# A change to a kernel

A Trainium2 kernel in raw Bass. Each change is traced through the code before it is run; then its result is given, and at the end why.

## The inputs

From the reference program:

~~~python
D_MODEL = 1024
BATCH = 1
SEQ = 256
DEPTH = 2
GRID_W = 64
CTX_LEN = 256
CHUNK = 128
Q_BLOCK = 128
ROPE_THETA = 10000.0
EPS = 1e-6
A_GROUPS = 4
A_GROUP_DIM = 128
A_WIDTH = A_GROUPS * A_GROUP_DIM
B_HEADS = 4
B_KV_HEADS = 2
B_HEAD_DIM = 128
B_Q_WIDTH = B_HEADS * B_HEAD_DIM
B_KV_WIDTH = B_KV_HEADS * B_HEAD_DIM
AB_IN_WIDTH = 2 * A_WIDTH + B_Q_WIDTH + 2 * B_KV_WIDTH
AB_OUT_WIDTH = A_WIDTH + B_Q_WIDTH
C_HEADS = 8
C_Q_RANK = 384
C_KV_RANK = 256
C_NOPE = 128
C_ROPE = 64
C_V = 128
D_FF = 2816
N_EXPERTS = 8
TOP_K = 2
D_FF_EXPERT = 3584
kernel_name = 'hybrid_gmlp_gqa_mla_moe_diffusion_trunk'
_drawn_inputs = setup_inputs
def setup_inputs(seed: int = 0) -> dict:
    key = jax.random.key(seed)
    keys = iter(jax.random.split(key, 40))
    f32 = jnp.float32
    def normal(shape, scale):
        return jax.random.normal(next(keys), shape, f32) * scale
    def gain(shape):
        return 1.0 + normal(shape, 0.02)
    ne = (DEPTH + 1) // 2
    no = DEPTH // 2
    return {
        'x': normal((BATCH, SEQ, D_MODEL), 1.0),
        'c': normal((BATCH, D_MODEL), 1.0),
        'ctx': normal((BATCH, CTX_LEN, D_MODEL), 1.0),
        'c_ctx': normal((D_MODEL,), 1.0),
        'ada_w': normal((DEPTH, D_MODEL, 6 * D_MODEL), 0.5 * D_MODEL ** -0.5),
        'ada_b': normal((DEPTH, 6 * D_MODEL), 0.02),
        'g_pre_mix': gain((DEPTH, D_MODEL)),
        'g_post_mix': gain((DEPTH, D_MODEL)),
        'g_pre_ffn': gain((DEPTH, D_MODEL)),
        'g_post_ffn': gain((DEPTH, D_MODEL)),
        'ab_w_in': normal((ne, D_MODEL, AB_IN_WIDTH), D_MODEL ** -0.5),
        'a_norm_g': gain((ne, A_WIDTH)),
        'a_ws': normal((ne, A_GROUPS, CHUNK, CHUNK), CHUNK ** -0.5),
        'a_bs': normal((ne, A_GROUPS, CHUNK), 0.02),
        'b_qnorm_g': gain((ne, B_HEAD_DIM)),
        'b_knorm_g': gain((ne, B_HEAD_DIM)),
        'ab_w_out': normal((ne, AB_OUT_WIDTH, D_MODEL), AB_OUT_WIDTH ** -0.5),
        'ffn_w_in': normal((ne, D_MODEL, 2 * D_FF), D_MODEL ** -0.5),
        'ffn_w_out': normal((ne, D_FF, D_MODEL), D_FF ** -0.5),
        'mla_w_dq': normal((no, D_MODEL, C_Q_RANK), D_MODEL ** -0.5),
        'mla_qnorm_g': gain((no, C_Q_RANK)),
        'mla_w_uq': normal((no, C_Q_RANK, C_HEADS * (C_NOPE + C_ROPE)), C_Q_RANK ** -0.5),
        'mla_w_dkv': normal((no, D_MODEL, C_KV_RANK + C_ROPE), D_MODEL ** -0.5),
        'mla_kvnorm_g': gain((no, C_KV_RANK)),
        'mla_w_ukv': normal((no, C_KV_RANK, C_HEADS * (C_NOPE + C_V)), C_KV_RANK ** -0.5),
        'mla_w_o': normal((no, C_HEADS * C_V, D_MODEL), (C_HEADS * C_V) ** -0.5),
        'moe_router': normal((no, D_MODEL, N_EXPERTS), D_MODEL ** -0.5),
        'moe_w_in': normal((no, N_EXPERTS, D_MODEL, 2 * D_FF_EXPERT), D_MODEL ** -0.5),
        'moe_w_out': normal((no, N_EXPERTS, D_FF_EXPERT, D_MODEL), D_FF_EXPERT ** -0.5),
    }
def setup_inputs(seed=0):
    import zlib
    import numpy as np
    out = dict(_drawn_inputs(seed))
    spreads = {}
    factors = {'g_pre_mix': 2.855,
     'g_post_mix': 2.866,
     'g_post_ffn': 5.996,
     'a_norm_g': 3.491,
     'a_bs': 3.044,
     'b_qnorm_g': 8.0,
     'b_knorm_g': 7.067,
     'mla_qnorm_g': 6.852,
     'mla_kvnorm_g': 3.679}
    for name, (base, spread) in spreads.items():
        noise = np.random.default_rng([zlib.crc32(name.encode()), seed]).standard_normal(out[name].shape)
        drawn = base * np.exp(spread * noise) if base else spread * noise
        out[name] = jnp.asarray(drawn.astype(out[name].dtype))
    for name, factor in factors.items():
        out[name] = (out[name] * factor).astype(out[name].dtype)
    return out
~~~

## The kernel

This version passes the check below. Parts that the changes do not touch are left out, as marked.

~~~python
from contextlib import ExitStack
import numpy as np
import concourse.bass as bass
from concourse import mybir
ALU = mybir.AluOpType
ACT = mybir.ActivationFunctionType
AXX = mybir.AxisListType.X
F32 = mybir.dt.float32
F32R = mybir.dt.float32r
BF16 = mybir.dt.bfloat16
I32 = mybir.dt.int32
U32 = mybir.dt.uint32
# ... lines 13 to 19 left out
LB = SEQ // P
# ... lines 21 to 26 left out
NE = 8
D_FFE = 3584
UNIT = 2048
RAW = 6
SPL = 3
FCH = 512
NCH = D_FFE // FCH
TOP = 2
NLATE = 4
VISIT = NCH * 6
KIND = "HLHLHLXL"
RANK = [None, 6, 1, 5, 2, 4, 0, 3]
LEAST = 3
FULLS = [sum(kind in "HX" for kind in KIND[:v]) for v in range(NE + 1)]
LIGHTS = [sum(kind in "XL" for kind in KIND[:v]) for v in range(NE + 1)]
# ... lines 42 to 46 left out
N_MLA = N_FOUT + 11
N_MOE = N_MLA + 13
# ... lines 49 to 52 left out
ADA_DONE = [f for f in range(20) if sum(ADA_AFTER[:f + 1]) % 8 == 0]
RAW_M = [u for u, kind in enumerate(ORDER) if kind == "m"]
RAW_A = [u for u, kind in enumerate(ORDER) if kind == "a"]
assert len(RAW_M) == N_MOE and len(RAW_A) == N_ADA
C_ID, C_TRI, C_IOTA = 0, 128, 256
C_CB, C_SB = 512, 768
C_CC, C_SC = 1024, 1152
C_EPS, C_I8 = 1280, 1281
C_D8 = 1289
C_IOL = 1298
C_ST = {"L": 1426, "X": 1490}
C_N = 1522
def constants():
    k = np.zeros((P, C_N), np.float32)
    k[:, C_ID:C_ID + P] = np.eye(P)
    k[:, C_TRI:C_TRI + P] = np.triu(np.ones((P, P)), 1)
    k[:, C_IOTA:C_IOTA + P] = np.arange(P)
    k[:, C_IOTA + P:C_IOTA + 2 * P] = P + np.arange(P) % GROUP["X"]
    k[:, C_IOL:C_IOL + P] = np.arange(P) % GROUP["L"]
    for kind, g in GROUP.items():
        k[:, C_ST[kind]:C_ST[kind] + g] = np.tile(np.eye(g), (P // g, 1))
    tok = np.arange(SEQ)
    row, col = (tok // GRID_W).astype(np.float32), (tok % GRID_W).astype(np.float32)
    for width, c0, s0 in ((HD, C_CB, C_SB), (CROPE, C_CC, C_SC)):
        nf = width // 4
        inv = np.float32(10000.0) ** (-np.arange(nf, dtype=np.float32) / np.float32(nf))
        ang = np.stack([row[:, None] * inv, col[:, None] * inv], axis=1).astype(np.float32)
        ang = np.broadcast_to(ang[:, :, None, :], (SEQ, 2, 2, nf))
        sign = np.array([-1.0, 1.0], np.float32)[None, None, :, None]
        for b in range(LB):
            t = slice(b * P, b * P + P)
            k[:, c0 + b * width:c0 + (b + 1) * width] = np.cos(ang[t]).reshape(P, width)
            k[:, s0 + b * width:s0 + (b + 1) * width] = (np.sin(ang[t]) * sign).reshape(P, width)
    k[:, C_EPS] = EPS
    k[:, C_I8:C_I8 + NE] = np.arange(NE)
    k[:, C_D8:C_D8 + NE] = NE - np.arange(NE)
    return k
def trunk(nc, x, c, ctx, c_ctx, ada_w, ada_b, g_pre_mix, g_post_mix, g_pre_ffn, g_post_ffn,
          ab_w_in, a_norm_g, a_ws, a_bs, b_qnorm_g, b_knorm_g, ab_w_out, ffn_w_in, ffn_w_out,
          mla_w_dq, mla_qnorm_g, mla_w_uq, mla_w_dkv, mla_kvnorm_g, mla_w_ukv, mla_w_o,
          moe_router, moe_w_in, moe_w_out, consts, out):
    es = ExitStack()
    with es:
        def sb(name, shape, dt=F32):
            return es.enter_context(nc.sbuf_tensor(name, shape, dt))
        def sem(name):
            return es.enter_context(nc.semaphore(name))
        raw = [sb(f"raw{i}", [P, UNIT]) for i in range(RAW)]
        high = [sb(f"high{i}", [P, UNIT], F32R) for i in range(SPL)]
        low = [sb(f"low{i}", [P, UNIT], F32R) for i in range(SPL)]
        X = sb("X", [P, NB, D])
        ah = sb("ah", [P, KD * NTOK], F32R)
        al = sb("al", [P, KD * NTOK], F32R)
        tmp = sb("tmp", [P, 2 * 512])
        K = sb("K", [P, C_N])
        mixc = sb("mixc", [P, 1280])
        vec = sb("vec", [P, 192])
        modall = sb("modall", [P, 96, 2])
        gcol = sb("gcol", [P, 32])
        grow = sb("grow", [32, P])
        scol = sb("scol", [P, 2, 2, KD, 2])
        sc = sb("sc", [P, 168])
        act2 = sb("act2", [P, KD, 32])
        late = sb("late", [P, 3, NE], I32)
        work = sb("work", [P, 11 * 1024])
        PS = es.enter_context(nc.psum_tensor("PS", [P, 8, 512], F32))
        gg_dram = nc.dram_tensor("gg_scratch", [6, D], F32).ap()
        ident = K[:, C_ID:C_ID + P]
        xn = work[:, 0:LB * D].rearrange("p (b d) -> p b d", b=LB)
        raw_loaded = [sem(f"raw_loaded{i}") for i in range(RAW)]
        high_made = sem("high_made")
        low_made = [sem(f"low_made{i}") for i in range(SPL)]
        unit_used = sem("unit_used")
        ada_used = sem("ada_used")
        def slot(n):
            return RAW_M[n] if n < N_MOE else n + N_ADA
        def raw_free(sp, u, it=0):
            if u < RAW:
                return
            if u - RAW < len(ORDER) and ORDER[u - RAW] == "a":
# ... lines 133 to 140 stand in the diff
            u = slot(n)
            raw_free(sp, u)
            sp.dma_start(place(u, src), src).then_inc(raw_loaded[u % RAW], 16)
        def expert_unit(sp, v, idx, src):
            u = slot(N_MOE + VISIT * v + idx)
            pv, pi = (v, idx - RAW) if idx >= RAW else (v - 1, VISIT + idx - RAW)
            if pv < 0:
                raw_free(sp, u)
# ... lines 149 to 155 stand in the diff
        def late_unit(sp, idx, ir, ih, src):
            u = slot(N_MOE + idx)
# ... lines 158 to 164 stand in the diff
            layer, g, k = a // 24, a // 8 % 3, a % 8
            raw_free(sp, u)
            sp.dma_start(raw[u % RAW][:, :], ada_w[layer, k * P:(k + 1) * P, g * UNIT:(g + 1) * UNIT]).then_inc(raw_loaded[u % RAW], 16)
        def split_high(act, n, it=(0, 0), width=UNIT):
            u = slot(n)
            act.wait_ge(raw_loaded[u % RAW], 16 * (u // RAW + 1) + it[0] * 16)
            if n >= SPL:
# ... lines 172 to 178 stand in the diff
                              high[n % SPL][:, c0:c1].bitcast(F32), ALU.subtract).then_inc(low_made[n % SPL], 1)
        def vector_low(dve, n, it=0, width=UNIT):
            split_low(dve, n, it, 0 if makers(n) == 1 else width // 2, width)
# ... lines 182 to 189 stand in the diff
            pe.matmul(o, sh, mh, start=start, stop=False)
            pe.matmul(o, sh, ml, start=False, stop=False)
            return pe.matmul(o, sl, mh, start=False, stop=stop)
        ahk = ah[:, :].rearrange("p (k t) -> p k t", k=KD)
        alk = al[:, :].rearrange("p (k t) -> p k t", k=KD)
        modv = modall[:, :, :].rearrange("p (l a k) s -> p l a k s", l=2, a=6)
        modc = modv.rearrange("p l (w t) k s -> p l w t k s", w=2)
        rows = [work[:, 8192:8704], mixc[:, 0:512]]
        U = work[:, 4096:6144].rearrange("p (b n) -> p b n", b=NB)
        V = work[:, 6144:8192].rearrange("p (b n) -> p b n", b=NB)
        Q = work[:, 0:2048].rearrange("p (b n) -> p b n", b=NB)
        KV = work[:, 2048:4096].rearrange("p (b n) -> p b n", b=NB)
        qT = work[:, 8192:10240].rearrange("p (h t) -> p h t", h=4)
        kT = work[:, 10240:11264].rearrange("p (h t) -> p h t", h=2)
        HID = work[:, 0:22 * 512].rearrange("p (f t) -> p f t", f=22)
        knT = work[:, 4096:8192].rearrange("p (h t) -> p h t", h=8)
        qnT = work[:, 8192:10240].rearrange("p (h t) -> p h t", h=8)
        krT = work[:, 10240:10752]
        V1 = work[:, 0:4096].rearrange("p (b n) -> p b n", b=NB)
        cqn = work[:, 0:768].rearrange("p (b n) -> p b n", b=2)
        ckvn = work[:, 768:1792].rearrange("p (b n) -> p b n", b=NB)
        kr2 = work[:, 1792:2304].rearrange("p (b n) -> p b n", b=NB)
        qrt = work[:, 2304:3328].rearrange("p (b n) -> p b n", b=2)
        rot = work[:, 4096:5120]
        GG = work[:, 4096:6144].rearrange("p (a n) -> p a n", a=2)
        ACC = work[:, 2048:4096].rearrange("p (b n) -> p b n", b=2)
        GGm = work[:, 4096:5120]
        sg = work[:, 5120:6144].rearrange("p (a n) -> p a n", a=2)
        hh = work[:, 6144:7168].rearrange("p (a n) -> p a n", a=2)
        yg = work[:, 7168:8192]
        SEL = work[:, 8192:8448].rearrange("p (b n) -> p b n", b=2)
        SELT = work[:, 8448:8704]
        RT = work[:, 8704:8768].rearrange("p (k n) -> p k n", k=KD)
        RTh, RTl = (t[:, 256:320].rearrange("p (k n) -> p k n", k=KD) for t in (ah, al))
        lT = work[0:NE, 5120:5376]
        rs = work[:, 8768:9024]
        tab = work[:, 9024:9024 + 8 * NE].rearrange("p (t b e) -> p t b e", t=4, b=LB)
        zero16 = work[:, 9216:9472].bitcast(BF16)
        lx = work[:, 9472:9984]
        lg, lu = X[:, 2, 0:512], X[:, 2, 512:1024]
        lsg, lh = X[:, 3, 0:256], X[:, 3, 256:512]
        lyg = mixc[:, 0:512]
        LSEL = mixc[:, 512:768].rearrange("p (b n) -> p b n", b=2)
        LSELT = mixc[:, 768:1024]
        anb, qgb, kgb = mixc[:, 0:512], mixc[:, 512:640], mixc[:, 640:768]
        g_post = [vec[:, 57 + 16 * w:73 + 16 * w].rearrange("p (l k) -> p l k", l=2) for w in range(2)]
        wsT = mixc[:, 768:1280].rearrange("p (g i) -> p g i", g=4)
        XC = X[:, 2:4, :].rearrange("p b d -> p (b d)")
        sgf = tmp[:, :].rearrange("p (a n) -> p a n", a=2)
        fh = ah[:, 0:2048].rearrange("p (a t) -> p a t", a=4)
        fl = al[:, 0:2048].rearrange("p (a t) -> p a t", a=4)
        cqh, cql = (t[:, 0:768].rearrange("p (k t) -> p k t", k=3) for t in (ah, al))
        ckh, ckl = (t[:, 768:1792].rearrange("p (k t) -> p k t", k=2) for t in (ah, al))
        och, ocl = (t[:, 2048:4096].rearrange("p (k t) -> p k t", k=8) for t in (ah, al))
        xgh, xgl = (t[:, 0:1024].rearrange("p (k t) -> p k t", k=KD) for t in (ah, al))
        hth, htl = (t[:, 1024:2048].rearrange("p (a t) -> p a t", a=2) for t in (ah, al))
        s = {}
        for name in """consts_loaded pack_loaded x_loaded mixc_loaded gg_loaded gg_stored
                rt_loaded rt_high rt_ready lt_copied logits_turned out_stored
                pack_turned vec_ready act_zeroed act_ready rows_copied cols_turned cols_taken cols_ready
                gate_cols gate_turned gate_rows ws_turned ws_ready dve_step
                gelu_made q_copied kv_copied gn_ms gn_root vn_ready mix_done gated cat_turned
                cat_high cat_low qk_turned qk_ready qn_ready kn_ready
                g_done u_done silu_made hid_made fd_high fd_ready
                c_copied c_turned c_scaled c_high c_ready kr_ready kr_turned kr_copied
                qr_done qr_copied qr_ready qr_turned qr_moved qn_done qn_moved kv_done kv_moved
                logits_done route1 route_exp mask_made pos_done route_ready
                sel_made gathered selt_done xg_scaled xg_high xg_ready selt_copied
                esilu_made h_made ht_done ht_high ht_ready y_gated scattered acc_made
                light_used lx_gathered lx_ready lg_copied lu_copied lsum_done lsilu_made lh_made
                resid_done resid_pool y_scaled y_done squared mean_made root_made""".split():
            s[name] = sem(name)
        PRE = [(NB, 0, 0), (NB, 0, 1), (NB, 1, 0), (LB, 1, 1)]
        pre = {n: sem(f"pre_{n}") for n in "diag turned scaled act_scaled high low pool_low".split()}
        DIAGS = [sum(p[0] for p in PRE[:i + 1]) for i in range(4)]
        RES = [(NB, 0), (NB, 2), (LB, 4), (LB, 5)]
        NORMS = [0, 2 * NB, 4 * NB, 4 * NB + 2 * LB]
        att = [{n: sem(f"att{i}_{n}") for n in "scored bias exp p turned pt o high low".split()} for i in range(2)]
        SS, MS, RSTD = 0, 4, 8
        YSS, YMS, YRSTD = 80, 84, 88
# ... lines 270 to 311 left out
        def low_ready(eng, i, k):
            eng.wait_ge(pre["pool_low" if k % 2 else "low"], KD // 2 * i + k // 2 + 1)
        def pre_low(eng, i, k):
# ... lines 315 to 317 left out
            eng.tensor_tensor(alk[:, k, 0:nb * P], SCR[k % 4][:, 0:nb * P],
                              ahk[:, k, 0:nb * P].bitcast(F32), ALU.subtract).then_inc(m["pool_low" if k % 2 else "low"], 1)
# ... lines 320 to 554 left out
        def ranked_expert(eng, r):
            return eng.value_load(late[0:1, 2, r:r + 1], min_val=0, max_val=NE - 1)
        def counts(v, h, i=0):
            return v * NCH + i * 2, h * NCH + i * 2
        def late_expert(eng, j):
            return (eng.value_load(late[0:1, 0, bass.ds(j, 1)], min_val=0, max_val=NE),
                    eng.value_load(late[0:1, 1, bass.ds(j, 1)], min_val=0, max_val=NE - 1))
        U0 = N_MOE
        UC = N_MOE + 4
        block = es.enter_context(nc.Block())
        @block.sync
        def _(sp):
# ... lines 567 to 584 left out
            abin_unit(0, 1)
            for a in range(12, 16):
                load_ada(sp, a)
            for kh in range(2):
                abin_unit(1, kh)
                for a in range(4):
                    load_ada(sp, 16 + 4 * kh + a)
            for ch in (2, 3):
                for kh in range(2):
                    abin_unit(ch, kh)
            for j in range(4):
                load_unit(sp, N_ABOUT + j, about[:, 2 * j:2 * j + 2, :])
            a = 24
            for j in range(11):
                for gu in range(2):
                    load_unit(sp, N_FIN + 2 * j + gu, fin[:, :, gu * D_FF + j * 256:gu * D_FF + (j + 1) * 256])
                for _ in range(ADA_AFTER[2 * j] + ADA_AFTER[2 * j + 1]):
                    load_ada(sp, a)
                    a += 1
            for j in range(11):
                load_unit(sp, N_FOUT + j, fout[:, 2 * j:2 * j + 2, :])
            for j in range(13):
                load_unit(sp, N_MLA + j, mla_src(j))
            def visit(v, e):
                wi, wo_ = rows_of(moe_w_in[0, e]), rows_of(moe_w_out[0, e])
                def up(idx, ch):
                    for j in range(4):
                        expert_unit(sp, v, idx + j, wi[:, 4 * (j % 2):4 * (j % 2) + 4, bass.ds(ch * FCH + (j // 2) * D_FFE, FCH)])
                def down(idx, ch):
                    for j in range(2):
                        expert_unit(sp, v, idx + j, wo_[:, bass.ds(4 * ch + 2 * j, 2), :])
                up(0, 0)
                for ch in range(1, NCH):
                    up(6 * ch - 2, ch)
                    down(6 * ch + 2, ch - 1)
                down(VISIT - 2, NCH - 1)
            def late_visit(v, h, e):
                wi, wo_ = rows_of(moe_w_in[0, e]), rows_of(moe_w_out[0, e])
                def up(idx, i, col):
                    for j in range(4):
                        late_unit(sp, idx + j, v * NCH + i, h * NCH + i,
                                  wi[:, 4 * (j % 2):4 * (j % 2) + 4, bass.ds(col + (j // 2) * D_FFE, FCH)])
                def down(idx, i, blk):
                    for j in range(2):
                        late_unit(sp, idx + j, v * NCH + i, h * NCH + i, wo_[:, bass.ds(blk + 2 * j, 2), :])
                up(0, 0, 0)
                with sp.Fori(0, 3) as i:
                    for j in range(2):
                        up(4 + 6 * j, i * 2, i * 1024 + (j + 1) * FCH)
                        down(8 + 6 * j, i * 2, i * 8 + j * 4)
                down(VISIT - 2, 0, 24)
            visit(0, 0)
            sp.wait_ge(s["route_ready"], 1)
            for v in range(1, NE):
                visit(v, ranked_expert(sp, RANK[v]))
            with sp.Fori(0, NLATE) as j:
                some, e = late_expert(sp, j)
                with sp.If(some > 0):
                    late_visit(j + NE, j + FULLS[NE], e)
            for b in range(LB):
                sp.wait_ge(s["resid_done" if b % 2 else "resid_pool"], 6)
                sp.dma_start(out[0, b * P:(b + 1) * P, :], X[:, b, :]).then_inc(s["out_stored"], 16)
            sp.wait_ge(s["out_stored"], 16 * LB)
        @block.gpsimd
        def _(pool):
            def unit(n):
                if n % SPL == SPL - 1:
                    pool_low(pool, n, 0, MLA_W[n - N_MLA] if N_MLA <= n < N_MOE else UNIT)
            pre_pool(pool, 0)
            for n in range(N_FIN + 2):
                unit(n)
            res_pool(pool, 0)
            pre_pool(pool, 1)
            for n in range(N_FIN + 2, N_MLA + 2):
                unit(n)
            res_pool(pool, 1)
            pre_pool(pool, 2)
            for n in range(N_MLA + 2, N_MOE):
                unit(n)
            res_pool(pool, 2)
# ... lines 665 to 681 stand in the diff
            for b, src in enumerate((x[0], ctx[0])):
                act.dma_start(X[:, 2 * b:2 * b + 2, :], src.rearrange("(b p) d -> p b d", p=P)).then_inc(s["x_loaded"], 16)
            act.dma_start(anb, a_norm_g[0].partition_broadcast(P)).then_inc(s["mixc_loaded"], 16)
            act.dma_start(qgb, b_qnorm_g[0].partition_broadcast(P)).then_inc(s["mixc_loaded"], 16)
            act.dma_start(kgb, b_knorm_g[0].partition_broadcast(P)).then_inc(s["mixc_loaded"], 16)
            act.dma_start(work[:, 10240:10752].rearrange("p (g i) -> p g i", g=4),
                          a_ws[0].rearrange("g i j -> i g j")).then_inc(s["mixc_loaded"], 16)
            act.wait_ge(s["pack_turned"], 1)
            act.wait_ge(s["act_zeroed"], 1)
            act.activation(act2[:, :, 0:2].rearrange("p k s -> p s k"), PS[:, 7, 0:16].rearrange("p (s k) -> p s k", s=2),
                           ACT.Silu).then_inc(s["act_ready"], 1)
            pre_act(act)
            split_high(act, 0)
            pre_act_chunks(act, 0)
            ahead = 1
            for ch in range(4):
                end = N_ABIN[ch] + 2
                for n in range(ahead, min(end + 2, N_ABOUT)):
                    split_high(act, n)
                ahead = max(ahead, min(end + 2, N_ABOUT))
                if ch >= 2:
                    act.wait_ge(s["gn_ms"], ch - 1)
                    act.activation(sc[:, 96:112], sc[:, 96:112], ACT.Sqrt).then_inc(s["gn_root"], 1)
                act.wait_ge(unit_used, end)
                for b in range(NB):
                    src = PS[:, (ch % 2) * 4 + b, :]
                    if ch < 2:
                        act.activation((U, V)[ch][:, b, :], src, ACT.Gelu_apprx_tanh).then_inc(s["gelu_made"], 1)
                    else:
                        act.activation((Q, KV)[ch - 2][:, b, :], src, ACT.Copy).then_inc(s[("q_copied", "kv_copied")[ch - 2]], 1)
            def gates_out(i, n, bank):
                act.wait_ge(s["gate_turned"], i + 1)
                act.activation(grow[0:8 * n, :], PS[0:8 * n, bank, 0:P], ACT.Copy).then_inc(s["gate_rows"], 1)
                act.wait_ge(s["gate_rows"], i + 1)
                act.dma_start(gg_dram[4 * i:4 * i + n].rearrange("g (k p) -> (g k) p", p=P), grow[0:8 * n, :]).then_inc(s["gg_stored"], 16)
            def qk_move(h):
                act.wait_ge(s["qk_turned"], h + 1)
                act.activation(qT[:, h, :] if h < 4 else kT[:, h - 4, :], PS[:, 6 + h % 2, :], ACT.Copy).then_inc(s["qk_ready"], 1)
            for h in range(4):
                qk_move(h)
            gates_out(0, 4, 0)
            act.wait_ge(s["gn_ms"], 3)
            act.activation(sc[:, 96:104], sc[:, 96:104], ACT.Sqrt).then_inc(s["gn_root"], 1)
            for g in range(4):
                act.wait_ge(s["cat_turned"], g + 1)
                act.activation(ahk[:, g, :], PS[:, 2 + g, :], ACT.Copy).then_inc(s["cat_high"], 1)
            for h in range(4, 6):
                qk_move(h)
            att_act(act, 0, lambda j: split_high(act, N_ABOUT + j))
            act.wait_ge(att[0]["o"], 8)
            act.wait_ge(s["gg_stored"], 16)
            act.dma_start(GG, gg_dram[0:2].partition_broadcast(P)).then_inc(s["gg_loaded"], 16)
            split_high(act, N_ABOUT + 3)
            split_high(act, N_FIN)
            norm_act(act, 0, ps_rows, lambda b: y_ready(act, 0, b, N_ABOUT + 4), lambda: split_high(act, N_FIN + 1))
            split_high(act, N_FIN + 2)
            pre_act_chunks(act, 1)
            def ffn_silu(f):
                if f % 2 == 0:
                    act.wait_ge(s["g_done"], f // 2 + 1)
                else:
                    act.wait_ge(unit_used, N_FIN + f)
                if f >= 2:
                    act.wait_ge(s["hid_made"], f - 1)
                act.activation(sgf[:, f % 2, :], PS[:, 2 * (f % 2), :], ACT.Silu).then_inc(s["silu_made"], 1)
            for f in range(21):
                ffn_silu(f)
                split_high(act, N_FIN + f + 3)
            ffn_silu(21)
            act.wait_ge(unit_used, N_FOUT)
            def hidden_high(f):
                act.wait_ge(s["hid_made"], f + 1)
                act.activation(fh[:, f % 4, :], HID[:, f, :], ACT.Copy).then_inc(s["fd_high"], 1)
            for f in range(4):
                hidden_high(f)
            split_high(act, N_FOUT + 2)
            for d in range(9):
                act.wait_ge(unit_used, N_FOUT + d + 1)
                for f in range(2 * d + 4, min(2 * d + 6, 22)):
                    hidden_high(f)
# ... lines 762 to 821 left out
            def silu(n, ih, par):
                act.wait_ge(unit_used, n + ih * 6)
# ... lines 824 to 834 left out
            def visit(v, h, l, kind, nxt):
                it = counts(v, h)
                split_high(act, U0 + 3, it)
                silu(U0 + 2, it[1], 0)
# ... lines 839 to 853 left out
                with act.Fori(0, 3) as i:
                    for j in range(2):
                        body(UC + 6 * j, i, j)
                split_high(act, UC + 36, it)
                split_high(act, UC + 37, it)
# ... lines 859 to 861 left out
                turned(it[1] + NCH, 0)
# ... lines 863 to 869 left out
            def light_visit(v, l, h, nxt):
                light_gate("L", l, 0)
                with act.Fori(0, NCH - 1) as i:
# ... lines 873 to 885 left out
            for v in range(NE):
                if KIND[v] == "L":
                    light_visit(v, LIGHTS[v], FULLS[v], (KIND + " ")[v + 1])
                else:
                    visit(v, FULLS[v], LIGHTS[v], KIND[v], (KIND + " ")[v + 1])
            act.wait_ge(s["route_ready"], 1)
            with act.Fori(0, NLATE) as j:
                some, e = late_expert(act, j)
                v, h = j + NE, j + FULLS[NE]
                with act.If(some > 0):
# ... lines 896 to 900 left out
            norm_act(act, 3, lambda b: ACC[:, b, :], lambda b: act.wait_ge(s["acc_made"], NE + NLATE + 1))
        @block.vector
        def _(dve):
# ... lines 904 to 1121 left out
            LOG, BEST, IDX, OH, SUMS, LATE = 0, 16, 192, 208, 34, 36
            dve.wait_ge(s["logits_done"], 1)
            dve.tensor_copy(lT, PS[0:NE, 0, 0:SEQ]).then_inc(s["lt_copied"], 1)
# ... lines 1125 to 1137 left out
            i8 = K[:, C_I8:C_I8 + NE].unsqueeze(1).broadcast_to([P, LB, NE])
            first, second = (rs[:, OH + 16 * t:OH + 16 * t + 16].rearrange("p (b e) -> p b e", b=LB) for t in range(2))
            for t, oh in enumerate((first, second)):
                last = dve.tensor_tensor(oh, i8, idxf[:, :, t:t + 1].broadcast_to([P, LB, NE]), ALU.is_equal)
            link(last)
            dve.tensor_tensor(tab[:, 1, :, :], first, second, ALU.add).then_inc(s["mask_made"], 1)
# ... lines 1144 to 1149 left out
            for t, oh in enumerate((first, second)):
                last = dve.tensor_tensor(oh, oh, sc[:, 146 + 2 * t:148 + 2 * t].unsqueeze(2).broadcast_to([P, LB, NE]), ALU.mult)
            link(last)
            link(dve.tensor_tensor(tab[:, 2, :, :], first, second, ALU.add))
# ... lines 1154 to 1157 left out
            cnt, key, top, cap = (rs[:, o:o + NE] for o in (LATE, LATE + NE, 224, 232))
            link(dve.tensor_copy(cnt, PS[:, 2, 16:24]))
            def rank_experts():
                link(dve.scalar_tensor_tensor(out=key, in0=cnt, scalar=float(NE), in1=K[:, C_D8:C_D8 + NE], op0=ALU.mult, op1=ALU.add))
# ... lines 1162 to 1169 left out
                dve.tensor_tensor(tab[:, 3, :, :], tab[:, 0, :, :], cap.unsqueeze(1).broadcast_to([P, LB, NE]), ALU.subtract)
                link(dve.tensor_tensor(key, cnt, cap, ALU.is_gt))
                link(dve.tensor_tensor(key, key, K[:, C_D8:C_D8 + NE], ALU.mult))
                link(dve.max(top, key))
                link(dve.tensor_copy(late[:, 0, :], top))
                link(dve.tensor_scalar(key, top, -1.0, float(NE), ALU.mult, ALU.add))
                dve.tensor_scalar(late[:, 1, :], key, float(NE - 1), None, ALU.min).then_inc(s["route_ready"], 1)
            def low_units(n, it, js):
                for j in js:
                    vector_low(dve, n + j, it)
            def hidden(count, n, ih, par):
                dve.wait_ge(s["esilu_made"], count)
                dve.wait_ge(unit_used, n + ih * 6)
# ... lines 1183 to 1221 left out
            def accumulate(w):
                dve.wait_ge(s["scattered"], w + 1)
                dve.wait_ge(s["acc_made"], w + 1)
                dve.tensor_tensor(ACC.rearrange("p b n -> p (b n)"), ACC.rearrange("p b n -> p (b n)"),
                                  PS[:, 2:6, :].rearrange("p a n -> p (a n)"), ALU.add).then_inc(s["acc_made"], 1)
# ... lines 1227 to 1235 left out
            def gated(kind, v, h, l):
                if kind in "HX":
                    dve.wait_ge(unit_used, N_MOE + VISIT + h * VISIT)
# ... lines 1239 to 1246 left out
            def visit(v, h, l, kind, nxt, e):
                ih = h * NCH
                low_units(U0, ih, (3,))
                if nxt and v:
                    accumulate(v - 1)
                hidden(ih + 1, U0 + 4, ih, 0)
# ... lines 1253 to 1257 left out
                def body(n, i, j):
                    c = ih + i * 2
# ... lines 1260 to 1267 left out
                with dve.Fori(0, 3) as i:
                    for j in range(2):
                        body(UC + 6 * j, i, j)
                low_units(UC + 36, ih, (0, 1))
                if nxt in ("H", "X"):
                    scaled(h + 1, 0)
                turned(ih + NCH, 0)
                if kind == "X":
                    light_hidden(kind, l, NCH - 1)
                if nxt in ("H", "X"):
# ... lines 1278 to 1280 left out
                    low_units(U0, ih + NCH, (0,))
# ... lines 1282 to 1284 left out
                if nxt in ("H", "X"):
                    low_units(U0, ih + NCH, (1, 2))
                if not nxt:
                    accumulate(v)
            def light_visit(v, l, h, nxt, e):
# ... lines 1290 to 1294 left out
                with dve.Fori(0, NCH - 1) as i:
# ... lines 1296 to 1319 left out
            dve.wait_ge(s["route_ready"], 1)
            for v in range(NE):
                nxt = KIND[v + 1] if v < NE - 1 else ""
                e = ranked_expert(dve, RANK[v + 1]) if nxt else None
                if KIND[v] == "L":
                    light_visit(v, LIGHTS[v], FULLS[v], nxt, e)
                else:
                    visit(v, FULLS[v], LIGHTS[v], KIND[v], nxt, e)
            accumulate(NE - 1)
            with dve.Fori(0, NLATE) as j:
                some, e = late_expert(dve, j)
                v, h = j + NE, j + FULLS[NE]
                with dve.If(some > 0):
                    gather_first(h, e, 3)
                    visit(v, h, 0, "H", "", None)
                with dve.Else():
                    dve.sem_inc(s["acc_made"], 1)
            dve.wait_ge(s["acc_made"], NE + NLATE + 1)
            norm_dve(dve, 3, lambda b: ACC[:, b, :], lambda b: GGm, link)
        @block.tensor
        def _(pe):
# ... lines 1341 to 1345 left out
            def ada(a, bank):
# ... lines 1347 to 1349 left out
                pe.wait_ge(raw_loaded[u % RAW], 16 * (u // RAW + 1))
                for q in range(4):
                    last = pe.matmul(PS[32 * q:32 * q + 32, bank, :], act2[:, k, :], raw[u % RAW][:, q * 512:(q + 1) * 512],
# ... lines 1353 to 1435 left out
            def row_products(o, wh, wl, a_h, a_l, first, final):
                for hf in range(2):
                    last = product(pe, PS[:, o + hf, :], a_h, a_l, wh[:, hf * 512:(hf + 1) * 512], wl[:, hf * 512:(hf + 1) * 512],
                                   first, final)
# ... lines 1440 to 1611 left out
            for k in range(KD):
                low_ready(pe, 3, k)
                last = product(pe, PS[0:NE, 0, 0:SEQ], RTh[:, k, :], RTl[:, k, :], ahk[:, k, 0:SEQ], alk[:, k, 0:SEQ], k == 0, k == KD - 1)
            last.then_inc(s["logits_done"], 1)
            pe.wait_ge(s["lt_copied"], 1)
            for b in range(LB):
                last = pe.transpose(PS[:, 1, NE * b:NE * (b + 1)], lT[:, b * P:(b + 1) * P], K[0:NE, C_ID:C_ID + NE])
# ... lines 1619 to 1634 left out
            def up(n, ih, parts=(0, 1), extra=None):
                for gu in parts:
                    for kh in range(2):
                        u = n + 2 * gu + kh
                        unit_ready(pe, u, ih)
# ... lines 1640 to 1647 left out
            def down(n, ih, count, par, extra=None):
                pe.wait_ge(s["ht_ready"], count)
                for j in range(2):
                    unit_ready(pe, n + j, ih)
# ... lines 1652 to 1664 left out
            def light_raw(kind, v, idx, a, chunks=0):
                u = slot(N_MOE + idx)
                if kind == "L":
                    pe.wait_ge(raw_loaded[u % RAW], 16 * (u // RAW + 1) + (v * NCH + chunks) * 16)
                return raw[u % RAW][:, :].rearrange("p (a n) -> p a n", a=a)
            def light_up_unit(kind, v, l, idx, chunks, gu, kh, wait=True):
                g = GROUP[kind]
                w = light_raw(kind, v, idx, 4, chunks)
# ... lines 1673 to 1684 left out
            def light_down_unit(kind, v, idx, chunks, j):
                g = GROUP[kind]
                w = light_raw(kind, v, idx, 2, chunks)
# ... lines 1688 to 1737 left out
            def turn_select(sel, bank):
                for b in range(LB):
                    pe.transpose(PS[:, bank, b * P:(b + 1) * P], sel[:, b, :], ident)
                for b in range(LB):
                    last = pe.matmul(PS[:, bank, 256:257], sel[:, b, :], gsel[:, b:b + 1], start=(b == 0), stop=(b == LB - 1))
                return last
            def visit(v, h, l, kind, nxt):
                ih = h * NCH
                pe.wait_ge(s["xg_ready"], h * 2 + 2)
                if kind == "X":
                    pe.wait_ge(s["lx_ready"], l + 1)
                up(U0, ih, (0,))
                if nxt and v:
                    scatter(v - 1, KIND[v - 1])
                for bank in (6, 7):
                    zeroed(bank)
                up(U0, ih, (1,))
                pe.wait_ge(s["acc_made"], v + 1)
                last = turn_select(SEL, 5)
                if kind == "X":
                    last = turn_select(LSEL, 4)
                last.then_inc(s["selt_done"], 1)
                if kind == "X":
                    zeroed(3)
                    for gu in range(2):
                        for kh in range(2):
                            light_up_unit(kind, v, l, 2 * gu + kh, 0, gu, kh, wait=(gu == 1))
                    pe.wait_ge(s["selt_copied"], v + 1)
                with pe.Fori(0, 3) as i:
                    for j in range(2):
                        c = ih + i * 2
                        turn(c + j + 1, j)
                        if kind == "X":
                            light_sums(kind, l * NCH + i * 2 + (j + 1))
                            up(UC + 6 * j, c, extra=lambda gu, kh: light_up_unit(kind, v, l, 4 + 6 * j + 2 * gu + kh, i * 2 + (j + 1), gu, kh))
                            pe.wait_ge(s["lh_made"], l * NCH + i * 2 + (j + 1))
                            down(UC + 6 * j + 4, c, c + j + 1, j, lambda q: light_down_unit(kind, v, 8 + 6 * j + q, i * 2, q))
                        else:
                            up(UC + 6 * j, c)
                            down(UC + 6 * j + 4, c, c + j + 1, j)
                if nxt in ("H", "X"):
                    gather(v + 1, h + 1, (0,))
                turn(ih + NCH, 0)
                if kind == "X":
                    light_sums(kind, l * NCH + NCH)
                if nxt in ("H", "X"):
                    gather(v + 1, h + 1, (1,))
                if nxt in ("X", "L"):
                    light_gather(nxt, v + 1)
                if kind == "X":
                    pe.wait_ge(s["lh_made"], l * NCH + NCH)
                    down(UC + 36, ih, ih + NCH, 0, lambda q: light_down_unit(kind, v, VISIT - 2 + q, 0, q))
                else:
                    down(UC + 36, ih, ih + NCH, 0)
                if not nxt:
                    scatter(v, kind)
            def light_visit(v, l, h, nxt):
                def ups(idx, chunks, parts=(0, 1)):
                    for gu in parts:
                        for kh in range(2):
                            light_up_unit("L", v, l, idx + 2 * gu + kh, chunks, gu, kh)
                def downs(idx, chunks):
                    for q in range(2):
                        light_down_unit("L", v, idx + q, chunks, q)
                pe.wait_ge(s["lx_ready"], l + 1)
                ups(0, 0, (0,))
                scatter(v - 1, KIND[v - 1])
                zeroed(6)
                ups(0, 0, (1,))
                pe.wait_ge(s["acc_made"], v + 1)
                turn_select(LSEL, 5).then_inc(s["selt_done"], 1)
                with pe.Fori(0, NCH - 1) as i:
                    light_sums("L", l * NCH + 1 + i)
                    ups(4, i)
                    pe.wait_ge(s["lh_made"], l * NCH + 1 + i)
                    downs(8, i)
                if nxt in ("H", "X"):
                    gather(v + 1, h)
                if nxt in ("X", "L"):
                    light_gather(nxt, v + 1)
                light_sums("L", l * NCH + NCH)
                pe.wait_ge(s["lh_made"], l * NCH + NCH)
                downs(VISIT - 2, 0)
            gather(0, 0)
            for v in range(NE):
                nxt = (KIND + " ")[v + 1].strip()
                if KIND[v] == "L":
                    light_visit(v, LIGHTS[v], FULLS[v], nxt)
                else:
                    visit(v, FULLS[v], LIGHTS[v], KIND[v], nxt)
            scatter(NE - 1, KIND[NE - 1])
            pe.wait_ge(s["route_ready"], 1)
            with pe.Fori(0, NLATE) as j:
                some, e = late_expert(pe, j)
                v, h = j + NE, j + FULLS[NE]
                with pe.If(some > 0):
                    gather(v, h)
                    visit(v, h, 0, "H", "")
_INS = ['x', 'c', 'ctx', 'c_ctx', 'ada_w', 'ada_b', 'g_pre_mix', 'g_post_mix', 'g_pre_ffn', 'g_post_ffn',
        'ab_w_in', 'a_norm_g', 'a_ws', 'a_bs', 'b_qnorm_g', 'b_knorm_g', 'ab_w_out', 'ffn_w_in', 'ffn_w_out',
        'mla_w_dq', 'mla_qnorm_g', 'mla_w_uq', 'mla_w_dkv', 'mla_kvnorm_g', 'mla_w_ukv', 'mla_w_o',
        'moe_router', 'moe_w_in', 'moe_w_out']
def kernel(**inputs):
    import concourse.bacc as _bacc
    from concourse.bass_utils import run_bass_kernel_spmd as _run
    nc = _bacc.Bacc("TRN2", target_bir_lowering=False, num_devices=1)
    arrays, args = {}, []
    for name in _INS + ["consts"]:
        a = np.ascontiguousarray(constants() if name == "consts" else inputs[name])
        arrays[f"in_{name}_dram"] = a
        args.append(nc.dram_tensor(f"in_{name}_dram", a.shape, mybir.dt.from_np(a.dtype), kind="ExternalInput").ap())
    args.append(nc.dram_tensor("out_0_dram", (1, SEQ, D), F32, kind="ExternalOutput").ap())
    trunk(nc, *args)
    r = _run(nc, [arrays], core_ids=[0])
    return r.results[0]["out_0_dram"]
~~~

## The check

Each version is built for the chip and then run in the instruction-level simulator with its race detector on. The run must end, and the outputs must be finite and agree with the reference within bounds. A version can fail by a data race, a semaphore race, a deadlock, NaN or inf, wrong values, a read of memory that it has not written, or a refusal by the build. The simulator fills memory that was never written with NaN and refuses most reads of bytes that still belong to an earlier tile.

## Change 1, to the kernel above

~~~diff
--- before.py
+++ after.py
@@ -133,8 +133,7 @@
                 sp.wait_ge(ada_used, RAW_A.index(u - RAW) + 1)
             else:
                 n = RAW_M.index(u - RAW) if u - RAW < len(ORDER) else u - RAW - N_ADA
-                m = makers(n)
-                sp.wait_ge(low_made[n % SPL], m * (n // SPL + 1) + it * (2 * m))
+                sp.wait_ge(low_made[n % SPL], lows(n))
         def place(u, src):
             return raw[u % RAW][:, 0:src.shape[1] * src.shape[2]].rearrange("p (a n) -> p a n", a=src.shape[1])
         def load_unit(sp, n, src):
@@ -149,7 +148,7 @@
             else:
                 if KIND[pv] in "HX":
                     n = N_MOE + VISIT * FULLS[pv] + pi
-                    sp.wait_ge(low_made[n % SPL], makers(n) * (n // SPL + 1))
+                    sp.wait_ge(low_made[n % SPL], lows(n))
                 if KIND[pv] in "XL":
                     sp.wait_ge(s["light_used"], VISIT * LIGHTS[pv] + pi + 1)
             sp.dma_start(place(u, src), src).then_inc(raw_loaded[u % RAW], 16)
@@ -158,7 +157,7 @@
             n = N_MOE + idx - RAW
             if idx < RAW:
                 sp.wait_ge(s["light_used"], VISIT * LIGHTS[NE])
-            sp.wait_ge(low_made[n % SPL], makers(n) * (n // SPL + 1) + ih * (2 * makers(n)))
+            sp.wait_ge(low_made[n % SPL], lows(n) + ih * 2)
             sp.dma_start(place(u, src), src).then_inc(raw_loaded[u % RAW], 16)
         def load_ada(sp, a):
             u = RAW_A[a]
@@ -172,7 +171,9 @@
                 act.wait_ge(unit_used, n - SPL + 1 + it[1] * 6)
             act.activation(high[n % SPL][:, 0:width], raw[u % RAW][:, 0:width], ACT.Copy).then_inc(high_made, 1)
         def makers(n):
-            return 2 if n % SPL == SPL - 1 else 1
+            return 2 if n % SPL == SPL - 1 and n < N_MOE else 1
+        def lows(n):
+            return sum(makers(q) for q in range(n % SPL, n + 1, SPL))
         def split_low(eng, n, it, c0, c1):
             eng.wait_ge(high_made, n + 1 + it * 6)
             eng.tensor_tensor(low[n % SPL][:, c0:c1], raw[slot(n) % RAW][:, c0:c1],
@@ -182,8 +183,7 @@
         def pool_low(pool, n, it=0, width=UNIT):
             split_low(pool, n, it, 0, width // 2)
         def unit_ready(pe, n, it=0):
-            m = makers(n)
-            pe.wait_ge(low_made[n % SPL], m * (n // SPL + 1) + it * (2 * m))
+            pe.wait_ge(low_made[n % SPL], lows(n) + it * 2)
         def halves(n, a, width=UNIT):
             return [t[n % SPL][:, 0:width].rearrange("p (a n) -> p a n", a=a) for t in (high, low)]
         def product(pe, o, sh, sl, mh, ml, start, stop):
@@ -665,17 +665,6 @@
             pre_pool(pool, 3)
             pool.memset(zero16, 0.0)
             pool.memset(ACC, 0.0).then_inc(s["acc_made"], 1)
-            first = next(n for n in range(N_MOE, N_MOE + 3) if n % SPL == SPL - 1)
-            with pool.Fori(0, FULLS[NE] * NCH) as i:
-                pool_low(pool, first, i)
-                pool_low(pool, first + 3, i)
-            pool.wait_ge(s["route_ready"], 1)
-            with pool.Fori(0, NLATE) as j:
-                some, e = late_expert(pool, j)
-                with pool.If(some > 0):
-                    with pool.Fori(0, NCH) as i:
-                        pool_low(pool, first, (j + FULLS[NE]) * NCH + i)
-                        pool_low(pool, first + 3, (j + FULLS[NE]) * NCH + i)
             res_pool(pool, 3)
         @block.scalar
         def _(act):
~~~

### Trace

1. The hunks in order.
 - `raw_free`: the wait on `low_made[n % SPL]` becomes `lows(n)`, and `it` is no longer used.
 - `expert_unit`: same semaphores, threshold `lows(n)`.
 - `late_unit`: threshold `lows(n) + ih * 2`.
 - `makers`: 2 only for `n % SPL == SPL - 1 and n < N_MOE`. `lows(n)` is new and sums makers over the class.
 - `unit_ready`: threshold `lows(n) + it * 2`.
 - gpsimd: the MoE loops of `pool_low`, with their `route_ready` wait and the `late_expert` loads, go. `res_pool(pool, 3)` now follows the ACC memset.

2. Numbers first. The load loops give 8 abin units, 4 about, 22 fin, 11 fout and 13 MLA. So N_FIN = 12, N_MLA = 45 and N_MOE = 58. Class 2 (pool-shared) is n = 2, 5, ..., 56 before the MoE, 19 units. The first MoE unit of class 2 is 59, which is expert index 1.

3. Who makes the low half of class 2 in the MoE now? `vector_low` runs `split_low(dve, n, it, 0 if makers(n) == 1 else width // 2, width)`. For n = 59 makers is 1, so c0 = 0 and Vector covers columns 0 to 2047. The printed calls `low_units(U0, ih, (3,))`, `(0,)`, `(1, 2)` and `low_units(UC + 36, ih, (0, 1))` cover units by index without skipping class 2. The loop body is left out, but it had to make the upper half of the same units before. For n below 58 both makers stay, and gpsimd's `unit(n)` still runs to N_MOE. No column is left unwritten on the printed lines.

4. Counts for PE. Before the MoE, `lows(56)` = 2 * 19 = 38, equal to the old 2 * (56 // 3 + 1). `lows(59)` = 39 and `lows(62)` = 40. One chunk has six units, two per class, each giving one increment, so each trip adds 2. For unit 59 at it = 7 the threshold is 39 + 14 = 53. The increments by then are 38 + 14 + 1 = 53. For class 0, n = 60: 21 + 2 * it, matching one maker. These agree for first, middle and last chunks.

5. Could an increment by gpsimd for unit 56 be confused with Vector's for unit 59? Vector's `split_low` waits `high_made >= 60`. Scalar makes high 59 only after `unit_used >= 57`, and PE uses 56 only after `low_made[2]` reaches 38. The two gpsimd/Vector increments for 56 therefore precede the 39th. The same chain protects the bytes of `low[2]`. Closed.

6. `raw_free` without `it`. Its printed callers, `load_unit`, `load_ada` and `expert_unit`, all pass none, so `it` was 0. For u - RAW holding an n below 58 the number is the old one. Fine.

7. `expert_unit` with pv >= 0. n = 58 + 42 * FULLS[pv] + pi. At FULLS = 1 and pi = 1, n = 101: 38 + (101 - 59) / 3 + 1 = 53. The total of `low_made[2]` after seven chunks (14) plus one is 38 + 15 = 53. Correct. Light visits make no lows and are skipped by FULLS, while `light_used` covers their slots.

8. `late_unit` at idx below RAW. Here n = 58 + idx - 6 lies below N_MOE, and the count must reach the previous full visit's unit n + 6 in chunk ih - 1. Required: `lows(n + 6) + 2 * (ih - 1)`.
 - idx 0, n = 52 (class 1): lows 18; lows(58) = 20; required 18 + 2 * ih. Matches.
 - idx 1, n = 53: lows(53) = 36; lows(59) = 39, because 56 still has two makers. Required 37 + 2 * ih, waited 36 + 2 * ih. One short.
 - idx 4, n = 56: 38 against lows(62) - 2 = 38. Matches.
 - idx >= 6: n is in the MoE and exact.

9. What does the short wait let through? The first late visit, j = 0, follows visit 7, kind L. The `light_used >= VISIT * LIGHTS[NE]` wait covers its slot's last reader, and earlier full visits are chained behind that. No harm there. At j = 1 the slot of idx 1 last held idx 37 of late visit 0. `light_used` is already met, and 36 + 2 * ih is met by the low of idx 34. The load could then overwrite raw while Vector still reads idx 37, or before. idx 0 only waits for idx 36, so nothing else closes it. This is a real race if two late visits run.

10. Do two late visits run? `late_visit` is under `sp.If(some > 0)`, and `late[:, 0, :]` holds the sorted `key` of experts with `cnt > cap`. L visits take ranks 6, 5, 4, 3 of the seven experts other than expert 0, and the L group is 64 wide by the C_ST spacing. H and X go to expert 0 and ranks 0 to 2. The total is 256 * 2 = 512 assignments, 64 on average. Two overflows need, for instance, ranks 3 and 4 both above 64, which means five of the seven experts above 64. Uneven routing makes that less likely, since the heaviest three take more of the total. The cap lines are left out and the routing counts cannot be formed from the printed code.

11. The removed gpsimd block. Its waits were `high_made` inside `split_low` and `route_ready`. The `value_load` of `late` on gpsimd goes with it, so no reader lacks its wait. `zero16` and ACC are written before, as they were, and `acc_made` is incremented once there. `res_pool(3)` is reached sooner. Its body is left out, and its own waits are not printed.

12. Vector's extra work. Fp32 subtract with two SBUF inputs into an F32R SBUF tile over 2048 columns is the operand form it already used for classes 0 and 1, all starting at partition 0. The Trainium skill's warning on two SBUF inputs in different quadrants does not apply. It also says Vector processes strictly in queue order; the change neither moves nor adds a wait in its stream, so no new cycle forms there. PE waits for Vector as it did for the upper half.

13. Weighing. On the main path every threshold agrees with the increments. The riskiest new access there is Vector's full-width write of `low[2]`, closed by `high_made` through `unit_used`. The one fault, idx 1 of a second late visit, is met only if at least two experts overflow their visits; it would be a data race on raw. The visit plan is laid out so that overflow is the exception, so a pass is forecast, with that race as the main doubt.

Verdict before the run: it passes the check (chance of passing: 73 in 100).

### Result

The version failed with a data race.

~~~text
RaceCondition: Single-core race (core 0)
READ(work) without proper synchronization with prior op WRITE(work) which is Pool instruction #46, but this READ is only synchronized with Pool instructions through #45.
Prior Instruction I-2538 :  PL Memset out=[dt.bfloat16@work_set+18432:[[22528, 128], [1, 512]]] mode=Const constant=0 
Current Instruction I-10376 :  PE Matmult out=[dt.float32@PS_set+3072:[[4096, 128], [1, 512]]] in=[dt.bfloat16@work_set+18432:[[22528, 128], [1, 512]], dt.bfloat16@work_set+18432:[[22528, 128], [1, 128]]] start_tensor_calc=True stop_tensor_calc=True tile_size=(128, 128) tile_position=(0, 0) 
~~~

## Trying a fix

The message names Pool instruction #46, the bf16 memset of 0 at `work` offset 18432. That is `pool.memset(zero16, 0.0)`, since `zero16` starts at fp32 column 9216. The reader is a PE matmul into `PS` offset 3072, bank 6, so likely `zeroed(6)` of visit 0. It is ordered behind Pool only through #45. The signal after the memset is `acc_made` on the ACC memset, but `visit` waits for it only after `zeroed(bank)`. Formerly `unit_ready` for unit 59, in the preceding `up(U0, ih, (0,))`, counted a later Pool increment. With the removed MoE `pool_low` loops and `makers(n)` now 1 there, that order is gone. PE needs `acc_made` at 1 before its first zeroing; one wait ahead of `gather(0, 0)` serves every visit. `late_unit` also needs `lows(n + RAW) - 2 + ih * 2`: at idx 1 it waits for 36 instead of 37, plus 2 * ih.

~~~diff
--- before.py
+++ after.py
@@ -158,5 +158,5 @@
             if idx < RAW:
                 sp.wait_ge(s["light_used"], VISIT * LIGHTS[NE])
-            sp.wait_ge(low_made[n % SPL], lows(n) + ih * 2)
+            sp.wait_ge(low_made[n % SPL], lows(n + RAW) - 2 + ih * 2)
             sp.dma_start(place(u, src), src).then_inc(raw_loaded[u % RAW], 16)
         def load_ada(sp, a):
@@ -1808,4 +1808,5 @@
                 pe.wait_ge(s["lh_made"], l * NCH + NCH)
                 downs(VISIT - 2, 0)
+            pe.wait_ge(s["acc_made"], 1)
             gather(0, 0)
             for v in range(NE):
~~~

The ACC memset follows the `zero16` memset on gpsimd, so `acc_made` at 1 orders #46 before all later PE reads. Vector's later increments wait for that first one, and nothing printed before the memsets needs PE work behind the new wait, so no deadlock is expected. The late threshold is exact: unit 59 in chunk ih - 1 gives 37 + 2 * ih. The main doubt is another access that leaned on the removed Pool loops, chiefly the unprinted body of `res_pool(pool, 3)`. Chance of passing: 82 in 100.

The patched version passed the check.

The run confirms that the reported race is gone with the `acc_made` wait in place; the patched version was not run on a chip. The patch cures the fault: the read is now ordered behind the memsets. It gives up a possible overlap of `gather(0, 0)` and the first `up` with Pool's memsets, and keeps the change otherwise. No run tested the `late_unit` hunk alone, so its need is argued by count only.

## Why change 1 failed

The rule that decides the case, that a read must be synchronized with the write before it, comes from the message. Before the change, Pool's own `low_made` increment for unit 59, issued behind both memsets, gave that order. The increment now awaited serves as well: by the Trainium skill's GPSIMD page, an instruction completes when all eight cores are done, and each core finishes its share of one before the next.

On a chip the order is missing too, though routing lies between; whether PE would ever arrive early is not run.

The trace in hindsight. Step 11 failed. It listed the removed loops' waits and concluded "no reader lacks its wait. `zero16` and ACC are written before, as they were, and `acc_made` is incremented once there." Being written earlier on Pool does not order PE, and the removed `pool_low` calls also incremented `low_made`, which PE awaited. Placing `zeroed(bank)` against `pe.wait_ge(s["acc_made"], v + 1)` in `visit` shows the read first. The body of `zeroed` is left out; that it reads `zero16` is inferred from its name and from the matmul in the message.

Step 12's "PE waits for Vector as it did for the upper half" passed over the same loss, and step 13 weighed the main-path thresholds by counts alone. The counts do agree, but they do not show which engine's increments make them up. Its "The one fault" is therefore false: the missing order on `zero16` lies on the main path and needs no overflow.

Step 8's shortfall at idx 1 holds, and the patched version supplies it: `lows(n + RAW) - 2` with n = 53 gives 39 - 2 = 37, and the other indices keep their thresholds. The message does not report that fault; nothing printed shows whether the two late visits that it needs were run.

To carry over. When work is moved off an engine, list every semaphore increment that goes with it. For each buffer that engine wrote or read earlier, such as a zero tile, find the wait that still orders the other engines' later conflicting accesses behind it.
